# A change to a kernel

A Trainium2 kernel in Tile. Each change is traced through the code before it is run; then its result is given, and at the end why.

## The inputs

From the reference program:

~~~python
D_MODEL = 1024
BATCH = 1
SEQ = 256
DEPTH = 2
HEAD_DIM = 64
ATT_HEADS = D_MODEL // HEAD_DIM
ATT_WIDTH = ATT_HEADS * HEAD_DIM
ROT_DIM = HEAD_DIM // 4
ROPE_THETA = 500000.0
DILATED_PATTERNS = ((128, 1), (512, 4), (2048, 16))
MAX_REACH = 2048
Q_BLOCK = 128
SSM_WIDTH = D_MODEL // 2
SSM_GROUP = 16
SSM_GROUPS = SSM_WIDTH // SSM_GROUP
SSM_STATE = 64
POOL_WIDTH = 2 * D_MODEL
POOL_WINDOWS = (2, 4, 8, 16)
POOL_GROUP = POOL_WIDTH // len(POOL_WINDOWS)
EVEN_IN = 4 * ATT_WIDTH + 2 * SSM_WIDTH
EVEN_OUT = ATT_WIDTH + SSM_WIDTH
ODD_IN = 2 * POOL_WIDTH
N_EVEN = (DEPTH + 1) // 2
N_ODD = DEPTH // 2
RMS_EPS = 1e-6
RET_HEAD_DIM = 128
RET_WIDTH = D_MODEL // 2
RET_HEADS = RET_WIDTH // RET_HEAD_DIM
HGRN_HEAD_DIM = 128
HGRN_WIDTH = D_MODEL - RET_WIDTH
HGRN_HEADS = HGRN_WIDTH // HGRN_HEAD_DIM
MIX_WIDTH = RET_WIDTH + HGRN_WIDTH
IN_WIDTHS = [RET_WIDTH] * 4 + [HGRN_WIDTH] * 5
IN_COLS = sum(IN_WIDTHS)
RET_CHUNK = 128
HGRN_CHUNK = 64
ROPE_BASE = 10000.0
def setup_inputs(seed=0):
    out = dict(first_inputs(seed))
    for name, value in second_inputs(seed + 1).items():
        if name != "x":
            out[name + "_2"] = value
    return out
def setup_inputs(seed=0):
    import zlib
    import numpy as np
    out = dict(_drawn_inputs(seed))
    spreads = {}
    factors = {'ssm_a_re': 8.0,
     'ssm_glu_b': 5.917,
     'norm1_g_2': 2.822,
     'ret_norm_g_2': 6.363,
     'hgrn_norm_g_2': 6.573,
     'lower_bounds_2': 8.0,
     'norm2_g_2': 4.292,
     'final_norm_g_2': 2.832}
    for name, (base, spread) in spreads.items():
        noise = np.random.default_rng([zlib.crc32(name.encode()), seed]).standard_normal(out[name].shape)
        drawn = base * np.exp(spread * noise) if base else spread * noise
        out[name] = __import__('jax').numpy.asarray(drawn.astype(out[name].dtype))
    for name, factor in factors.items():
        out[name] = (out[name] * factor).astype(out[name].dtype)
    return out
~~~

## The kernel

This version passes the check below. Parts that the changes do not touch are left out, as marked.

~~~python
import math
from contextlib import ExitStack
import numpy as np
import concourse.bass as bass
import concourse.tile as tile
from concourse import mybir
from concourse._compat import with_exitstack
F32 = mybir.dt.float32
F32R = mybir.dt.float32r
BF16 = mybir.dt.bfloat16
I32 = mybir.dt.int32
U8 = mybir.dt.uint8
AF = mybir.ActivationFunctionType
OP = mybir.AluOpType
MAGIC = 12582912.0
EPS = 1e-6
D = 1024
T = 256
LEVELS = (1, 2, 4, 8, 16, 32, 64)
class Space:
    def __init__(self, *sizes):
        self.sizes = sizes
        self.log = []
        self.plan = None
        self.hook = None
        self.at = 0
    def event(self, *e):
        self.log.append(e)
    def take(self, n, region):
        k = self.at
        self.at += 1
        self.event("take", k, n, region)
        return k, (self.plan[0][k] if self.plan else 0)
    def give(self, k):
        self.event("give", k)
        if self.hook:
            self.hook()
    def place(self, order=(), size_of=None):
# ... lines 39 to 56 left out
        for r, size in enumerate(self.sizes):
            live, boxes = [], [(-1, -1, 0, 0)] + (gaps if r else [])
            for k, (t, n, reg) in take.items():
                if reg != r:
                    continue
                live = [x for x in live if x[2] > t]
                at = 0
                for a, b, _ in sorted(live):
                    if a - at >= n:
                        break
                    at = max(at, b)
                assert at + n <= size, ("no space", r, at + n)
                live.append((at, at + n, end.get(k, last)))
                addr[k] = at
                boxes.append((t, end.get(k, last), at, at + n))
            B.append(np.array(boxes, dtype=np.int64))
        waddr, when = {}, {}
        nxt = 0
        def room(r, n, t, d, grid):
            size = self.sizes[r]
            busy = sorted((x[2], x[3]) for x in B[r][(B[r][:, 0] < d) & (B[r][:, 1] > t)])
            spots = [size - n] + [a - n for a, _ in reversed(busy)]
            if grid:
                spots = list(range(size - n, -1, -BLOCK)) + (spots if grid == 1 else [])
            for a in spots:
                if 0 <= a <= size - n and not any(x < a + n and a < y for x, y in busy):
                    return a
            return None
        for t in range(last):
            while nxt < len(order):
                w = order[nxt]
                n, d = size_of(w), done[w]
                for r in range(len(self.sizes)):
                    spot = room(r, n, t, d, GRID.get(w[0], 0))
                    if spot is not None:
                        break
                else:
                    assert used[w] > t, ("weight does not fit", w)
                    break
                waddr[w] = (r, spot)
                when.setdefault(t, []).append(w)
                B[r] = np.vstack([B[r], [[t, d, spot, spot + n]]])
                nxt += 1
        return addr, waddr, when
class Buf:
    def __init__(self, space, region, ap, shape, dt):
        self.space, self.base = space, ap
        self.n = int(np.prod(shape))
        self.k, self.a = space.take(self.n, region)
        self.set(shape, dt)
    def set(self, shape, dt):
        self.ap = view(self.base[:, self.a:self.a + self.n], shape, dt)
    def __getitem__(self, k):
        return self.ap[k]
    def free(self):
        self.space.give(self.k)
def view(ap, shape, dt):
    if dt is not F32 and dt is not F32R:
        ap = ap.bitcast(dt)
    if len(shape) > 1:
        names = "abcdefg"[:len(shape)]
        ap = ap.rearrange("p (%s) -> p %s" % (" ".join(names), " ".join(names)),
                          **{k: s for k, s in zip(names[1:], shape[1:])})
    return ap
TUNE = dict(ssm=0.8, h0=0.55, h1=1.0, pr=0, pl=0, hg=2.0, rs=0.3, ro=1.0, pre=3)
KM = 2
BLOCK = 2048
GRID = dict(w_gate_2=2, w_up_2=2, w_down_2=2, w_out_2=2, even_w_in=1, even_w_out=1, odd_w_in=1, odd_w_out=1, w_in_2=1)
SLAB = 31 * 1024
RSLAB = 14 * 1024 + 512
@with_exitstack
def tile_net(ctx, tc, A, out, phases, space, rspace):
    nc = tc.nc
    const = ctx.enter_context(tc.tile_pool(name="const", bufs=1))
    rpool = ctx.enter_context(tc.tile_pool(name="rpool", bufs=1))
    small = ctx.enter_context(tc.tile_pool(name="small", bufs=4))
    psum = ctx.enter_context(tc.tile_pool(name="psum", bufs=4, space=bass.MemoryType.PSUM))
    slab = const.tile([128, SLAB], F32, name="slab")
    second = [None, 0]
    ring = []
    def second_is(dt):
        if dt is F32R and second[1] is not dt:
            second[:] = [rpool.tile([128, RSLAB], F32R, tag="second", name="rslab"), dt]
            ring[:] = [[Buf(rspace, 0, second[0], [512], F32R) for _ in range(4)] for _ in range(2)]
        elif dt is F32:
            for b in sum(ring, []):
                b.free()
            second[:] = [rpool.tile([128, RSLAB], F32, tag="second", name="mslab"), dt]
            space.event("open")
            pump()
    def act(shape, dt=F32):
        if dt is F32R:
            return Buf(rspace, 0, second[0], shape, dt)
        if second[1] is F32:
            return Buf(space, 1, second[0], shape, dt)
        return Buf(space, 0, slab, shape, dt)
    def mm():
        return psum.tile([128, 512], F32, tag="mm", name="mm", bufs=4)
    def ax():
        return psum.tile([128, 512], F32, tag="ax", name="ax", bufs=4)
    held = []
    def work(shape, dt=F32):
        b = act(shape, dt)
        held.append(b)
        return b.ap
    W = {}
    def w_src(item):
        name, idx, lay, r0, r1, c0, c1 = item
        a = A[name]
        if lay == "pack":
            return a
        for k in idx:
            a = a[k]
        if lay == "pk":
            return a.rearrange("(p k) f -> p k f", p=128)[:, r0:r1, c0:c1]
        if lay == "kp":
            return a.rearrange("(k p) f -> p k f", p=128)[:, r0:r1, c0:c1]
        return a.rearrange("g (k p) f -> p g k f", p=128)[:, r0:r1]
    def pump():
        if space.plan is None:
            return
        _, waddr, when = space.plan
        for t in sorted(when):
            if t >= len(space.log):
                break
            for item in when.pop(t):
                src = w_src(item)
                shape = list(src.shape[1:])
                n = int(np.prod(shape))
                r, a = waddr[item]
                W[item] = view((second[0] if r else slab)[:, a:a + n], shape, F32)
                nc.sync.dma_start(W[item], src)
    space.hook = pump
    def weight(item):
        space.event("use", item)
        if space.plan is None:
            src = w_src(item)
            shape = list(src.shape[1:])
            return view(slab[:, 0:int(np.prod(shape))], shape, F32)
        pump()
        return W[item]
    def done(item):
        space.event("done", item)
        pump()
    def pack(name, w=None):
        w = weight(pack_item(name)) if w is None else w
        r, at = {}, 0
        for nm, shape in PACKS[name][0]:
            n = int(np.prod(shape))
            r[nm] = view(w[:, at:at + n], list(shape), F32)
            at += n
        return r
    bg = []
    def strand(g, rate):
        bg.append([g, rate, 0.0])
    def tick():
        for b in list(bg):
            b[2] += b[1]
            while b[2] >= 1.0:
                b[2] -= 1.0
                try:
                    next(b[0])
                except StopIteration:
                    bg.remove(b)
                    break
    def drain(*gs):
        while bg:
            tick()
        for g in gs:
            for _ in g:
                pass
    cnt = [0]
    pre = []
    def presplit(ph):
        if ph not in phases:
            return
        item = FIRST[ph]
        w = weight(halves(item)[0])
        for j in range(TUNE["pre"]):
            pre.append(split_(w[:, j, :]))
    def split(w):
        if pre:
            return pre.pop(0)
        if TUNE["pr"]:
            with tc.high_priority(TUNE["pr"]):
                return split_(w)
        return split_(w)
    def split_(w):
        n = w.shape[-1]
        hi, lo = (r[cnt[0] % 4].ap for r in ring)
        nc.scalar.activation(hi, w, AF.Copy)
        cnt[0] += 1
        e = nc.gpsimd if TUNE["pl"] and cnt[0] % TUNE["pl"] == 0 else nc.vector
        e.tensor_tensor(lo, w, hi, op=OP.subtract)
        return hi, lo
    def proj_tok(w, ks, xs, ps, first, last):
        for j, k in enumerate(ks):
            hi, lo = split(w[:, j, :])
            for i in range(2):
                s = slice(i * 128, i * 128 + 128)
                st, sp = first and j == 0, last and j == len(ks) - 1
                nc.tensor.matmul(ps[i], lhsT=xs[0][:, k, s], rhs=hi, start=st, stop=False)
                nc.tensor.matmul(ps[i], lhsT=xs[1][:, k, s], rhs=hi, start=False, stop=False)
                nc.tensor.matmul(ps[i], lhsT=xs[0][:, k, s], rhs=lo, start=False, stop=sp)
            tick()
    def proj_T(w, ks, xs, ps, first=True, last=True):
        for j, k in enumerate(ks):
            hi, lo = split(w[:, j, :])
            for c in range(4):
                o = ps[c // 2].rearrange("p (a t) -> p a t", a=2)[:, c % 2, :]
                s = slice(c * 128, c * 128 + 128)
                st = first and j == 0 and c % 2 == 0
                sp = last and j == len(ks) - 1
                nc.tensor.matmul(o, lhsT=hi[:, s], rhs=xs[0][:, k, :], start=st, stop=False, skip_group_check=True)
                nc.tensor.matmul(o, lhsT=hi[:, s], rhs=xs[1][:, k, :], start=False, stop=False, skip_group_check=True)
                nc.tensor.matmul(o, lhsT=lo[:, s], rhs=xs[0][:, k, :], start=False, stop=sp, skip_group_check=True)
            tick()
    def halves(item):
        name, idx, lay, r0, r1, c0, c1 = item
        m = (r0 + r1) // 2
        return [(name, idx, lay, r0, m, c0, c1), (name, idx, lay, m, r1, c0, c1)]
    def dense_tok(item, xs):
        ps = [mm(), mm()]
        for n, h in enumerate(halves(item)):
            proj_tok(weight(h), range(h[3], h[4]), xs, ps, n == 0, n == 1)
            done(h)
        return ps
    def dense_T(item, xs, ps):
        for n, h in enumerate(halves(item)):
            proj_T(weight(h), range(h[3], h[4]), xs, ps, n == 0, n == 1)
            done(h)
        return ps
    def dense_rows(item, xs, k0, ps, first, last):
        two = halves(item)
        w = [weight(h) for h in two]
        def part(n, j, hf):
            proj_tok(w[n][:, j:j + 1, hf * 512:hf * 512 + 512], [k0 + 2 * n + j], xs, [ps[0][hf], ps[1][hf]],
                     first and n == 0 and j == 0, last and n == 1 and j == 1)
        if last:
            for m in range(8):
                part(m // 2 % 2, m % 2, m // 4)
            for h in two:
                done(h)
        else:
            for m in range(8):
                part(m // 4, m // 2 % 2, m % 2)
                if m % 4 == 3:
                    done(two[m // 4])
    def sink(n):
        return small.tile([128, n], BF16, tag="sink", name="sink", bufs=1)
    def rstd_from(ss, n, width):
        v = small.tile([128, n], F32, tag=f"rv{n}", name="rv")
        nc.vector.tensor_scalar(v, ss, 1.0 / width, EPS, op0=OP.mult, op1=OP.add)
        r = small.tile([128, n], F32, tag=f"rr{n}", name="rr")
        nc.gpsimd.tensor_tensor(r, v, mhalf[:, 0:1].to_broadcast([128, n]), op=OP.pow)
        return r
    stats = []
    def rstd_of(ss):
        v = small.tile([128, 2], F32, tag="rv2", name="rv")
        nc.vector.scalar_tensor_tensor(v, ss[:, 0:2], EPS, ss[:, 2:4], op0=OP.add, op1=OP.add)
        r = small.tile([128, 2], F32, tag="rr2", name="rr")
        nc.gpsimd.tensor_tensor(r, v, mhalf[:, 0:1].to_broadcast([128, 2]), op=OP.pow)
        return r
    def square(acc, d, dve=False):
        if dve:
            nc.vector.scalar_tensor_tensor(sink(512), d, 1.0 / D, d, op0=OP.mult, op1=OP.mult, accum_out=acc)
        else:
            nc.scalar.activation(sink(512), d, AF.Square, scale=1.0 / 32, accum_out=acc)
    def x_piece(i, h, dve=False):
        if not stats:
            stats.append(small.tile([128, 4], F32, tag="xss", name="xss"))
        square(stats[0][:, 2 * h + i:2 * h + i + 1], xr[:, i, 512 * h:512 * h + 512], dve)
    def x_stats():
        if not stats:
            for h in range(2):
                for i in range(2):
                    x_piece(i, h, i == 1)
        return rstd_of(stats.pop())
    def x_add(i, h, y):
        s = slice(512 * h, 512 * h + 512)
        nc.vector.tensor_tensor(xr[:, i, s], xr[:, i, s], y, op=OP.add)
        x_piece(i, h)
    def diag(r):
        dg = [small.tile([128, 128], F32, tag="diag", name="diag", bufs=2) for _ in range(2)]
        for i in range(2):
            nc.vector.tensor_scalar(dg[i], ident, r[:, i:i + 1], None, op0=OP.mult)
        return dg
    def turned(gain, dg):
        hi = act([8, 256], F32R)
        lo = act([8, 256], F32R)
        for g in range(4):
            p = ax().rearrange("p (a t) -> p a t", a=2)
            for a in range(2):
                k = 2 * g + a
                for i in range(2):
                    nc.tensor.matmul(p[:, a, i * 128:i * 128 + 128], lhsT=xr[:, i, 128 * k:128 * k + 128], rhs=dg[i],
                                     start=True, stop=True, skip_group_check=True)
            for a in range(2):
                k = 2 * g + a
                nc.scalar.activation(hi[:, k, :], p[:, a, :], AF.Copy, scale=gain[:, k:k + 1])
                nc.vector.scalar_tensor_tensor(lo[:, k, :], p[:, a, :], gain[:, k:k + 1], hi[:, k, :],
                                               op0=OP.mult, op1=OP.subtract)
        return hi, lo
    def norm_T(gain):
        return turned(gain, diag(x_stats()))
    def raw_T(gain):
        xs = turned(gain, (ident, ident))
        return xs, x_stats()
    def silu2(outp, ps, shape):
        b = act([512])
        t = b.ap
        tv = t if len(shape) == 1 else t.rearrange("p (a b) -> p a b", a=shape[0])
        nc.scalar.activation(tv, ps, AF.Tanh, scale=0.5)
        nc.vector.scalar_tensor_tensor(outp, tv, 1.0, ps, op0=OP.add, op1=OP.mult)
        b.free()
    def post_add(ps, row):
        ss = small.tile([128, 4], F32, tag="yss", name="yss")
        t = work([4, 512])
        for h in range(2):
            for i in range(2):
# ... lines 377 to 381 left out
        for h in range(2):
            for i in range(2):
                s = slice(512 * h, 512 * h + 512)
                nc.vector.scalar_tensor_tensor(xr[:, i, s], t[:, 2 * h + i], r[:, i:i + 1], xr[:, i, s],
                                               op0=OP.mult, op1=OP.add)
                x_piece(i, h)
    xr = const.tile([128, 2, D], F32, name="xr")
    nc.sync.dma_start(xr, A["x"][0].rearrange("(i p) d -> p i d", p=128))
    ident = const.tile([128, 128], F32, name="ident")
    nc.gpsimd.dma_start(ident, A["ident"])
    gtile = const.tile([128, PACKS["pG"][1]], F32, name="gtile")
    gains = pack("pG", gtile)
    ones = const.tile([128, 128], F32, name="ones")
    nc.gpsimd.memset(ones, 1.0)
    mhalf = const.tile([128, 1], F32, name="mhalf")
    nc.vector.memset(mhalf, -0.5)
    def phase_A():
        V, G, S = nc.vector, nc.gpsimd, nc.scalar
# ... lines 400 to 405 left out
        def s16():
            return work([16])
        def vexp(x):
            y, n, r, u, o = s16(), s16(), s16(), s16(), s16()
# ... lines 410 to 424 left out
        V.tensor_tensor(th, aim, dt, op=OP.mult)
        V.tensor_scalar(n, th, 1.0 / (2 * math.pi), MAGIC, op0=OP.mult, op1=OP.add)
        V.tensor_scalar(n, n, MAGIC, None, op0=OP.subtract)
# ... lines 428 to 433 left out
        phi, ph, pl = s16(), s16(), s16()
# ... lines 435 to 437 left out
        V.tensor_scalar(ph, phi, big, big, op0=OP.add, op1=OP.subtract)
        V.tensor_tensor(pl, phi, ph, op=OP.subtract)
        V.tensor_tensor(t0, are, dt, op=OP.mult)
        rho = vexp(t0)
        def sincos(so, co, f, tmp):
            S.activation(so, f, AF.Sin, scale=6.2831845)
            S.activation(tmp, f, AF.Abs)
            S.activation(co, tmp, AF.Sin, scale=-6.2831845, bias=hpi[:, 0:1])
        hpi = work([1])
        V.memset(hpi, math.pi / 2)
        def chunk(col):
            return ("even_w_in", (0,), "kp", 0, 8, col, col + 512)
# ... lines 450 to 456 left out
            def table1(ct):
                f0, f1 = act([4, 256]), act([4, 256])
                for jj in range(4):
                    S.activation(f0[:, jj], trow, AF.Copy, scale=ph[:, 4 * ct + jj:4 * ct + jj + 1])
                V.tensor_scalar(f1.ap, f0.ap, MAGIC, MAGIC, op0=OP.add, op1=OP.subtract)
                f0v, f1v = (x.ap.rearrange("p a t -> p (a t)") for x in (f0, f1))
                G.tensor_tensor(f0v, f0v, f1v, op=OP.subtract)
                G.tensor_tensor(f1.ap, trow[:, None, :].to_broadcast([128, 4, 256]),
                                pl[:, 4 * ct:4 * ct + 4, None].to_broadcast([128, 4, 256]), op=OP.mult)
                G.tensor_tensor(f0v, f0v, f1v, op=OP.add)
                tab[ct] = (f0, f1)
            def table2(ct):
                f0, f1 = tab[ct]
                f0v, f1v = (x.ap.rearrange("p a t -> p (a t)") for x in (f0, f1))
                V.tensor_scalar(f1.ap, f0.ap, MAGIC, MAGIC, op0=OP.add, op1=OP.subtract)
                G.tensor_tensor(f0v, f0v, f1v, op=OP.subtract)
            def table3(ct):
                f0, f1 = tab[ct]
                sn, cs = act([4, 256]), act([4, 256])
                sincos(sn.ap, cs.ap, f0.ap, f1.ap)
                f0.free()
                f1.free()
                bp = act([2, 4, 128])
                for m, b in enumerate((b_re, b_im)):
                    G.tensor_tensor(bp[:, m].rearrange("p j (h n) -> p (j h) n", h=2),
                                    b[:, ct, :][:, None, :].to_broadcast([128, 8, 64]),
                                    bmask[:, :, None].to_broadcast([128, 8, 64]), op=OP.mult)
                tab[ct] = (sn, cs, bp)
            def rot(ct, jj):
                sn, cs, _ = tab[ct]
                return (x[:, jj][:, None, :].to_broadcast([128, 2, 256]) for x in (cs, sn))
            def enter(ct, jj):
                pb = ax().rearrange("p (a t) -> p a t", a=2)
                for m in range(2):
                    nc.tensor.matmul(pb[:, m, :], lhsT=tab[ct][2][:, m, jj], rhs=uT[:, ct, :], start=True, stop=True,
                                     skip_group_check=True)
                cb, sb = rot(ct, jj)
                ra, rb = act([2, 256]), act([2, 256])
                V.tensor_tensor(ra.ap, pb, cb, op=OP.mult)
                V.tensor_tensor(rb.ap, pb, sb, op=OP.mult)
                G.tensor_tensor(ra[:, 0], ra[:, 0], rb[:, 1], op=OP.add)
                G.tensor_tensor(ra[:, 1], ra[:, 1], rb[:, 0], op=OP.subtract)
                pend[ct, jj] = (ra, rb)
# ... lines 500 to 619 left out
        def qk_chunk(c, isq, dst):
            col = (0 if isq else 1024) + 512 * c
            ps = dense_tok(chunk(col), xs)
            for i in range(2):
# ... lines 624 to 629 left out
                t = [small.tile([128, 8, 8], F32, tag=f"rp{m}", name=f"rp{m}", bufs=2) for m in range(4)]
# ... lines 631 to 641 left out
        def v_chunk(c, dst):
            col = 2048 + 512 * c
            ps = dense_tok(chunk(col), xs)
            for i in range(2):
                S.activation(dst[:, i], ps[i], AF.Copy, scale=0.5)
        def gT_chunk(col, dst):
            ps = dense_T(chunk(col), xs, [mm(), mm()])
            for a in range(2):
                silu2(dst[:, 2 * a:2 * a + 2, :], ps[a].rearrange("p (a t) -> p a t", a=2), [2])
        def heads(qT, kT, vt, sgT, mo):
            nb = k2["nbias"]
            sc, tr = {}, {}
            def scores(ct, hh):
# ... lines 655 to 657 left out
                st = small.tile([128, 6], F32, tag="hst", name="hst")
# ... lines 659 to 674 left out
            def turn(ct, hh):
                pt = ax()
                s = sc.pop((ct, hh))
                for m in range(3):
                    nc.tensor.transpose(pt[:, 128 * m:128 * m + 128], s[:, 128 * m:128 * m + 128], ident)
                s.free()
                s = act([384])
                S.activation(s.ap, pt[:, 0:384], AF.Copy)
                tr[ct, hh] = s
# ... lines 684 to 712 left out
        def group(c, rest):
            qT, kT = act([4, 256]), act([4, 256])
            qk_chunk(c, True, qT)
            qk_chunk(c, False, kT)
            vt = act([2, 512])
            v_chunk(c, vt)
            sgT = act([4, 256])
            gT_chunk(3072 + 512 * c, sgT)
            mo = (act([4, 256], F32R), act([4, 256], F32R))
            return heads(qT, kT, vt, sgT, mo), mo
# ... lines 723 to 745 left out
    def phase_B():
        V = nc.vector
# ... lines 748 to 753 left out
        def axs():
            return [ax(), ax()]
# ... lines 756 to 774 left out
        def out_mm(g, z):
            item = ("odd_w_out", (0,), "kp", 4 * g, 4 * g + 4, 0, 1024)
            dense_rows(item, z, 0, yp, g == 0, g == 3)
            z[0].free()
            z[1].free()
# ... lines 780 to 822 left out
    def phase_C(L):
        V, G = nc.vector, nc.gpsimd
# ... lines 825 to 829 left out
        rh = small.tile([128, 2], F32, tag="rh", name="rh")
        V.tensor_scalar(rh, rx, 0.5, None, op0=OP.mult)
        rhv = small.tile([128, 2], F32, tag="rhv", name="rhv")
# ... lines 833 to 846 left out
        def chunk(n):
            return ("w_in_2", (L,), "kp", 0, 8, 512 * n, 512 * n + 512)
        def tok(n):
            return dense_tok(chunk(n), xs)
        lfh, lfl, kTT = [], [], []
        for d, n in enumerate((5, 6)):
# ... lines 853 to 856 left out
            for i in range(2):
                nc.scalar.activation(kk[:, i], ps[i], AF.Tanh, scale=rh[:, i:i + 1])
                if L == 0:
                    nc.scalar.activation(e[:, i], ps[i], AF.Abs, scale=rx[:, i:i + 1])
                    V.tensor_scalar(z[:, i], ps[i], rx[:, i:i + 1], 0.0, op0=OP.mult, op1=OP.min)
                else:
                    V.tensor_scalar(e[:, i], ps[i], rx[:, i:i + 1], -44.0, op0=OP.mult, op1=OP.max)
            nc.scalar.activation(e.ap, e.ap, AF.Exp, scale=-1.0)
# ... lines 865 to 868 left out
            V.tensor_tensor(z.ap, z.ap, e.ap, op=OP.subtract)
            nc.scalar.activation(lh.ap, z.ap, AF.Copy)
            V.tensor_tensor(ll.ap, z.ap, lh.ap, op=OP.subtract)
            V.tensor_scalar(kk.ap, kk.ap, -0.5, 0.5, op0=OP.mult, op1=OP.add)
            if L:
                V.tensor_tensor(kk.ap, kk.ap, lb[:, None, :].to_broadcast([128, 2, 512]), op=OP.mult)
            for i in range(2):
                p = ax().rearrange("p (c t) -> p c t", c=4)
                for m in range(4):
                    nc.tensor.transpose(p[:, m, :], kk[:, i, m * 128:m * 128 + 128], ident)
                nc.scalar.activation(kt[:, :, i * 128:i * 128 + 128], p, AF.Copy)
            z.free()
            kk.free()
# ... lines 882 to 888 left out
        qTT = act([4, 256])
        ps = dense_T(chunk(4), xs, [mm(), mm()])
        pr = ax()
        dg = diag(rx)
        for i in range(2):
            nc.tensor.matmul(pr[:, 128 * i:128 * i + 128], lhsT=ones, rhs=dg[i], start=True, stop=True,
                             skip_group_check=True)
        rrow = act([256])
        nc.scalar.activation(rrow.ap, pr[:, 0:256], AF.Copy)
        for a in range(2):
            q = act([2, 256])
# ... lines 900 to 909 left out
        PT = [act([4, 256]) for _ in range(2)]
# ... lines 911 to 914 left out
        def hgrn():
            for i in range(2):
                zs = []
                for hp in range(2):
                    E = []
                    for m in range(4):
                        e = act([2, 512])
                        for hh in range(2):
                            h = 2 * hp + hh
                            lh, ll = (lfh[0], lfl[0]) if m < 2 else (lfh[1], lfl[1])
                            p = ax()
                            s = slice(h * 128, h * 128 + 128)
                            nc.tensor.matmul(p, lhsT=lh[:, i, s], rhs=mf[:, m, 64 * i:64 * i + 512], start=True, stop=False)
                            nc.tensor.matmul(p, lhsT=ll[:, i, s], rhs=mf[:, m, 64 * i:64 * i + 512], start=False, stop=True)
# ... lines 929 to 931 left out
                    zk, zq = act([2, 7, 128]), act([2, 7, 128])
                    hs = slice(2 * hp, 2 * hp + 2)
                    ts = slice(i * 128, i * 128 + 128)
                    for m, (src, dst, half) in enumerate(((kTT[0], zk, 0), (qTT, zq, 1), (kTT[1], zk, 1), (qTT, zq, 0))):
                        for l, B in enumerate(LEVELS):
# ... lines 937 to 940 left out
                        yield
                    zf, zb = (zk128, zq128) if i == 0 else (zq128, zk128)
                    sf, sb = (kTT[0], qTT) if i == 0 else (qTT, kTT[1])
                    for m in range(2):
                        tq = slice(i * 128 + 64 * m, i * 128 + 64 * m + 64)
                        G.tensor_tensor(zf[:, hs, tq], E[m][:, :, 448 * i:448 * i + 64], sf[:, hs, tq], op=OP.mult)
                        G.tensor_tensor(zb[:, hs, tq], E[2 + m][:, :, 448 * i:448 * i + 64], sb[:, hs, tq], op=OP.mult)
# ... lines 948 to 954 left out
                    for hh in range(2):
                        nc.tensor.matmul(p[:, 128 * hh:128 * hh + 128], lhsT=kd[:, hh], rhs=qTT[:, 2 * hp + hh, ts],
                                         start=True, stop=True, skip_group_check=True)
                    dst = PT[i][:, hs, ts]
                    nc.scalar.activation(dst, p[:, 0:256].rearrange("p (h t) -> p h t", h=2), AF.Copy)
                    kd.free()
                    for l in range(7):
                        p = ax()
                        for hh in range(2):
                            nc.tensor.matmul(p[:, 128 * hh:128 * hh + 128], lhsT=zk[:, hh, l], rhs=zq[:, hh, l],
                                             start=True, stop=True, skip_group_check=True)
                        V.copy_predicated(dst, mk.bitcast(I32)[:, l, :][:, None, :].to_broadcast([128, 2, 128]),
                                          p[:, 0:256].rearrange("p (h t) -> p h t", h=2))
# ... lines 968 to 974 left out
            for j in range(2):
                p = ax()
                for h in range(4):
                    o = 1 - j
                    nc.tensor.matmul(p[:, 128 * h:128 * h + 128], lhsT=zk128[:, h, j * 128:j * 128 + 128],
                                     rhs=zq128[:, h, o * 128:o * 128 + 128], start=True, stop=True,
                                     skip_group_check=True)
                nc.scalar.activation(PT[j][:, :, o * 128:o * 128 + 128], p.rearrange("p (h t) -> p h t", h=4), AF.Copy)
            yield
        def hgrn_out():
            for i in range(2):
                p = ax()
                for h in range(4):
                    s = slice(h * 128, h * 128 + 128)
                    for j in range(2):
                        nc.tensor.matmul(p[:, s], lhsT=PT[j][:, h, i * 128:i * 128 + 128], rhs=hv[:, j, s],
                                         start=(j == 0), stop=(j == 1), skip_group_check=True)
                ss = small.tile([128, 1], F32, tag="hss", name="hss")
                nc.scalar.activation(sink(512), p, AF.Square, accum_out=ss)
# ... lines 994 to 1000 left out
        def to_mix(a, i, c0, g):
# ... lines 1002 to 1004 left out
            p = ax().rearrange("p (c t) -> p c t", c=4)
            ts = slice(i * 128, i * 128 + 128)
            for m in range(4):
                nc.tensor.transpose(p[:, m, :], a[:, m * 128:m * 128 + 128], ident)
            b = act([4, 128])
            V.scalar_tensor_tensor(b.ap, p, 0.5, g[:, :, None].to_broadcast([128, 4, 128]), op0=OP.mult, op1=OP.mult)
            nc.scalar.activation(mxh[:, c0:c0 + 4, ts], b.ap, AF.Copy)
            V.tensor_tensor(mxl[:, c0:c0 + 4, ts], b.ap, mxh[:, c0:c0 + 4, ts], op=OP.subtract)
            b.free()
        def silu_tok(n, dst):
            ps = tok(n)
            for i in range(2):
                t = act([512])
                nc.scalar.activation(t.ap, ps[i], AF.Tanh, scale=rh[:, i:i + 1])
                V.scalar_tensor_tensor(dst[:, i], t.ap, 1.0, ps[i], op0=OP.add, op1=OP.mult)
                t.free()
        strand(hgrn(), TUNE["hg"])
        pvs = tok(7)
        for i in range(2):
            nc.scalar.activation(hv[:, i], pvs[i], AF.Copy, scale=rhv[:, i:i + 1])
        def rope(n):
            ps = tok(n)
            xT = act([4, 256])
            for i in range(2):
                a, b = act([512]), act([512])
                t, t2 = act([4, 64]), act([4, 64])
                nc.scalar.activation(a.ap, ps[i], AF.Copy, scale=rx[:, i:i + 1])
                av = a.ap.rearrange("p (h c d) -> p h c d", c=2, d=64)
                bv = b.ap.rearrange("p (h c d) -> p h c d", c=2, d=64)
# ... lines 1034 to 1042 left out
                for m in range(4):
                    nc.tensor.transpose(p[:, m, :], b[:, m * 128:m * 128 + 128], ident)
                nc.scalar.activation(xT[:, :, i * 128:i * 128 + 128], p, AF.Copy)
                for x in (t, t2, a, b):
                    x.free()
# ... lines 1048 to 1052 left out
        RP = []
        dec = pack(f"pD{L}")["decay"]
        def ret_scores():
            RP.extend(act([4, 256]) for _ in range(2))
            for h in range(4):
                p = ax().rearrange("p (j t) -> p j t", j=2)
                for j in range(2):
                    nc.tensor.matmul(p[:, j, :], lhsT=rT[1][:, h, j * 128:j * 128 + 128], rhs=rT[0][:, h, :],
                                     start=True, stop=True, skip_group_check=True)
                for j in range(2):
                    V.tensor_tensor(RP[j][:, h, :], p[:, j, :], dec[:, h, j, :], op=OP.mult)
# ... lines 1064 to 1067 left out
        def ret_out():
            for i in range(2):
                p = ax()
                for h in range(4):
                    s = slice(h * 128, h * 128 + 128)
                    for j in range(2):
                        nc.tensor.matmul(p[:, s], lhsT=RP[j][:, h, i * 128:i * 128 + 128], rhs=rv[:, j, s],
                                         start=(j == 0), stop=(j == 1), skip_group_check=True)
                ss = small.tile([128, 4], F32, tag="ss4", name="ss4")
                a = act([4, 128])
# ... lines 1078 to 1094 left out
        for i in range(2):
            nc.scalar.activation(rv[:, i], ps[i], AF.Copy, scale=rx[:, i:i + 1])
        strand(ret_out(), TUNE["ro"])
        silu_tok(8, sgh)
        xs[0].free()
        xs[1].free()
        drain(hgrn_out())
        for b in PT + RP + [hv, zk128, zq128, sgh, sgr, rv]:
            b.free()
        pump()
        ps = [[mm(), mm()], [mm(), mm()]]
        for k in range(2):
            item = ("w_out_2", (L,), "kp", 4 * k, 4 * k + 4, 0, 1024)
            dense_rows(item, mix, 4 * k, ps, k == 0, k == 1)
        mix[0].free()
        mix[1].free()
        for h in range(2):
            for i in range(2):
                x_add(i, h, ps[i][h])
    def phase_M(L):
        V, G = nc.vector, nc.gpsimd
        second_is(F32)
        gain, wr = gains[f"norm2_g{L}"], gains[f"w_router{L}"]
        i32, tri = gains["iota32"], gains["tri"]
        V.tensor_tensor(wr, wr, gains[f"norm2_r{L}"][:, :, None].to_broadcast([128, 8, 32]), op=OP.mult)
        xT = act([8, 256])
        pl = ax()
        def logits(k):
            c = slice(32 * (k % 4), 32 * (k % 4) + 32)
            nc.tensor.matmul(pl[c, 0:256], lhsT=wr[:, k, :], rhs=xT[:, k, :], start=(k < 4), stop=(k > 3),
                             skip_group_check=True)
        for g in range(4):
            p = mm().rearrange("p (a t) -> p a t", a=2)
            for a in range(2):
                for i in range(2):
                    k = 2 * g + a
                    nc.tensor.transpose(p[:, a, i * 128:i * 128 + 128], xr[:, i, 128 * k:128 * k + 128], ident)
            if g < 3:
                nc.scalar.activation(xT[:, 2 * g:2 * g + 2, :], p, AF.Copy)
            else:
                V.tensor_copy(xT[:, 2 * g:2 * g + 2, :], p)
            if g == 2:
                for k in range(4):
                    logits(k)
        for k in range(4, 8):
            logits(k)
        r = x_stats()
        xT.free()
        lg = work([256])
        V.tensor_copy(lg, pl[:, 0:256])
        pt = ax()
        for i in range(2):
            nc.tensor.matmul(pt[:, 16 * i:16 * i + 16], lhsT=lg[:, 128 * i:128 * i + 128], rhs=gains["join"],
                             start=True, stop=True, skip_group_check=True)
        ptv = pt[:, 0:32].rearrange("p (i e) -> p i e", i=2)
        mx = small.tile([128, 2], F32, tag="mx", name="mx")
        V.tensor_reduce(mx, ptv, axis=mybir.AxisListType.X, op=OP.max)
        V.scalar_tensor_tensor(mx, mx, -1.0, r, op0=OP.mult, op1=OP.mult)
        af = small.tile([128, 2, 16], F32, tag="af", name="af", bufs=1)
        sm = small.tile([128, 2], F32, tag="sm", name="sm")
        for i in range(2):
            nc.scalar.activation(af[:, i], ptv[:, i], AF.Exp, scale=r[:, i:i + 1], bias=mx[:, i:i + 1],
                                 accum_out=sm[:, i:i + 1])
        V.reciprocal(sm, sm)
        V.tensor_tensor(af, af, sm[:, :, None].to_broadcast([128, 2, 16]), op=OP.mult)
        pa = ax()
        for i in range(2):
            nc.tensor.transpose(pa[0:16, 128 * i:128 * i + 128], af[:, i], ident)
        at = work([256])[0:16]
        V.tensor_copy(at, pa[0:16, 0:256])
        wk = work([256])[0:16]
        src = at
        for k in range(4):
            m8 = small.tile([16, 8], F32, tag="m8", name="m8")
            V.max(out=m8, in_=src)
            V.match_replace(out=wk, in_to_replace=m8, in_values=src, imm_value=-1.0)
            src = wk
        pp = ax()
        for i in range(2):
            nc.tensor.transpose(pp[:, 16 * i:16 * i + 16], wk[:, 128 * i:128 * i + 128], ident[0:16, 0:16])
        sel = small.tile([128, 2, 16], F32, tag="sel", name="sel", bufs=1)
        V.tensor_scalar(sel, pp[:, 0:32].rearrange("p (i e) -> p i e", i=2), 0.0, None, op0=OP.is_lt)
        pc = ax()
        nc.tensor.matmul(pc[:, 0:32], lhsT=tri, rhs=sel.rearrange("p i e -> p (i e)"), start=True, stop=False,
                         skip_group_check=True)
        nc.tensor.matmul(pc[:, 16:32], lhsT=ones, rhs=sel[:, 0], start=False, stop=True, skip_group_check=True)
        pos = small.tile([128, 2, 16], F32, tag="pos", name="pos", bufs=1)
        V.tensor_tensor(pos, pc[:, 0:32].rearrange("p (i e) -> p i e", i=2), sel, op=OP.mult)
        xe = act([8, 512])
        def gather(gr, e0, e1, ks):
            n, m = 32 * (e1 - e0), len(ks)
            p = ax()
            for j, k in enumerate(ks):
                for i in range(2):
                    nc.tensor.matmul(p[:, n * j:n * j + n], lhsT=xr[:, i, k::8], rhs=gr[:, i, :],
                                     start=(i == 0), stop=(i == 1), skip_group_check=True)
            d = xe[:, ks[0]:ks[0] + m, 32 * e0:32 * e1]
            if m == 1 and ks[0] % 2:
                nc.scalar.activation(d[:, 0], p[:, 0:n], AF.Copy, scale=gain[:, ks[0]:ks[0] + 1])
            else:
                V.tensor_tensor(d, p[:, 0:n * m].rearrange("p (k c) -> p k c", k=m),
                                gain[:, ks[0]:ks[0] + m, None].to_broadcast([128, m, n]), op=OP.mult)
        g0 = act([2, 4, 32])
        V.tensor_tensor(g0.ap, pos[:, :, 0:4, None].to_broadcast([128, 2, 4, 32]),
                        i32[:, None, None, :].to_broadcast([128, 2, 4, 32]), op=OP.is_equal)
        V.tensor_tensor(g0.ap, g0.ap, r[:, :, None, None].to_broadcast([128, 2, 4, 32]), op=OP.mult)
        g0v = g0.ap.rearrange("p i e c -> p i (e c)")
        gather(g0v, 0, 4, range(0, 2))
        gather(g0v, 0, 4, range(2, 4))
        ohs = act([2, 16, 32])
        gr = act([2, 16, 32])
        af5 = small.tile([128, 2, 16], F32, tag="af5", name="af5", bufs=1)
        V.tensor_scalar(af5, af, 0.5, None, op0=OP.mult)
        for i in range(2):
            V.tensor_tensor(ohs[:, i], pos[:, i, :, None].to_broadcast([128, 16, 32]),
                            i32[:, None, :].to_broadcast([128, 16, 32]), op=OP.is_equal)
            G.tensor_tensor(gr[:, i], ohs[:, i], r[:, i:i + 1, None].to_broadcast([128, 16, 32]), op=OP.mult)
            G.tensor_tensor(ohs[:, i], ohs[:, i], af5[:, i, :, None].to_broadcast([128, 16, 32]), op=OP.mult)
        grv = gr.ap.rearrange("p i e c -> p i (e c)")
        yb = act([1024])
        G.memset(yb.ap, 0.0)
        y = None
        for e in range(16):
            es = slice(32 * e, 32 * e + 32)
            pgu = []
            for nm in ("w_gate_2", "w_up_2"):
                p = ax()
                for k0 in range(0, 8, KM):
                    if e == 0 and nm == "w_gate_2" and k0 < 4:
                        gather(g0v, 0, 4, range(k0 + 4, k0 + 6))
                    item = (nm, (L, e), "pk", k0, k0 + KM, 0, 1024)
                    w = weight(item)
                    for k in range(KM):
                        for c in range(4):
                            kk = k0 + k
                            nc.tensor.matmul(p[32 * c:32 * c + 32, 0:256], lhsT=xe[:, kk, es],
                                             rhs=w[:, k, 256 * c:256 * c + 256], start=(kk == 0), stop=(kk == 7),
                                             skip_group_check=True)
                    done(item)
                pgu.append(p)
            if e == 0:
                g0.free()
            if e == 2:
                for k in range(8):
                    gather(grv[:, :, 128:512], 4, 16, [k])
                gr.free()
            t, h = act([256]), act([256])
            nc.scalar.activation(t.ap, pgu[0][:, 0:256], AF.Tanh, scale=0.5)
            V.scalar_tensor_tensor(t.ap, t.ap, 1.0, pgu[0][:, 0:256], op0=OP.add, op1=OP.mult)
            V.tensor_tensor(h.ap, t.ap, pgu[1][:, 0:256], op=OP.mult)
            p = ax()
            for a in range(2):
                nc.tensor.transpose(p[:, 128 * a:128 * a + 128], h[:, 128 * a:128 * a + 128], ident)
            hT = act([2, 128])
            V.tensor_copy(hT.ap, p[:, 0:256].rearrange("p (a t) -> p a t", a=2))
            t.free()
            h.free()
            p = ax()
            for k0 in range(0, 8, KM):
                item = ("w_down_2", (L, e), "kp", k0, k0 + KM, 0, 1024)
                w = weight(item)
                for k in range(KM):
                    kf = k0 + k
                    cc, a = kf // 2, kf % 2
                    for c in range(4):
                        nc.tensor.matmul(p[32 * c:32 * c + 32, 0:256], lhsT=hT[:, a, 32 * cc:32 * cc + 32],
                                         rhs=w[:, k, 256 * c:256 * c + 256], start=(kf == 0), stop=(kf == 7),
                                         skip_group_check=True)
                done(item)
            hT.free()
            b = yb
            for c in range(4):
                q = slice(32 * c, 32 * c + 32)
                if c % 2:
                    nc.scalar.activation(b[q, 256 * c:256 * c + 256], p[q, 0:256], AF.Copy)
                else:
                    V.tensor_copy(b[q, 256 * c:256 * c + 256], p[q, 0:256])
            p = ax()
            for i in range(2):
                for c in range(4):
                    nc.tensor.matmul(p[32 * c:32 * c + 32, 128 * i:128 * i + 128], lhsT=ohs[:, i, e, :], rhs=ident,
                                     start=True, stop=True, skip_group_check=True)
            sT = act([256])
            nc.scalar.activation(sT.ap, p[:, 0:256], AF.Copy)
            if y is None:
                y = [[mm(), mm()], [mm(), mm()]]
            for i in range(2):
                for hf in range(2):
                    nc.tensor.matmul(y[i][hf], lhsT=sT[:, 128 * i:128 * i + 128], rhs=b[:, 512 * hf:512 * hf + 512],
                                     start=(e == 0), stop=(e == 15))
            sT.free()
        for hf in range(2):
            for i in range(2):
                x_add(i, hf, y[i][hf])
        for b in [yb, xe, ohs] + held:
            b.free()
        held[:] = []
        space.event("close")
    for ph in phases:
        pump()
        if ph == ("B" if "B" in phases else phases[0]):
            nc.scalar.dma_start(gtile, A["pG"])
        for b in held:
            b.free()
        held[:] = []
        if ph[0] in "ABC":
            second_is(F32R)
        if ph == "A":
            phase_A()
        elif ph == "B":
            phase_B()
        elif ph[0] == "C":
            phase_C(int(ph[1]))
        elif ph[0] == "M":
            phase_M(int(ph[1]))
        elif ph == "F":
            frow = pack("pF")["final_norm_g"]
            r = x_stats()
            for i in range(2):
                nc.vector.scalar_tensor_tensor(xr[:, i], xr[:, i], r[:, i:i + 1], frow, op0=OP.mult, op1=OP.mult)
                nc.sync.dma_start(out[0, i * 128:i * 128 + 128, :], xr[:, i])
            done(pack_item("pF"))
    if phases[-1] != "F":
        nc.sync.dma_start(out[0].rearrange("(i p) d -> p i d", p=128), xr)
def pack_item(name):
    return (name, (), "pack", 0, 0, 0, 0)
def _packs():
    p = {}
    p["pA"] = [("pre_norm0", (8,)), ("ssm_a_re", (16,)), ("ssm_a_im", (16,)), ("ssm_log_dt", (16,)), ("trow", (256,)),
               ("ssm_b_re", (4, 64)), ("ssm_b_im", (4, 64)), ("ssm_c_re", (16, 16)), ("ssm_c_im", (16, 16)),
               ("bmask", (8,)), ("ssm_d", (4,)), ("ssm_glu_b", (4,)), ("ropc", (2, 8)), ("rops", (2, 8))]
    p["pA2"] = [("nbias", (384,)), ("post_norm0", (1024,))]
    p["pB"] = [("pre_norm1", (8,)), ("pool_scale", (16,)), ("icnt", (4, 16)), ("post_norm1", (1024,))]
    for L in range(2):
        p[f"pE{L}"] = [("hmat", (4, 576))] + ([("lower0", (512,)), ("lower1", (512,))] if L else [])
        p[f"pH{L}"] = [("hmask", (7, 128))]
        p[f"pR{L}"] = [("rotc", (2, 64)), ("rots", (2, 64))]
        p[f"pD{L}"] = [("decay", (4, 2, 256))]
    p["pG"] = [("iota32", (32,)), ("tri", (128,)), ("join", (16,))]
    for L in range(2):
        p["pG"] += [(f"norm1_g{L}", (8,)), (f"ret_norm_g{L}", (4,)), (f"hgrn_norm_g{L}", (4,)),
                    (f"norm2_g{L}", (8,)), (f"norm2_r{L}", (8,)), (f"w_router{L}", (8, 32))]
    p["pF"] = [("final_norm_g", (1024,))]
    return {k: (v, sum(int(np.prod(s)) for _, s in v)) for k, v in p.items()}
PACKS = _packs()
# ... lines 1340 to 1370 left out
def _split_items(p):
    for ph in "ABC":
        for k in [k for k in p if k[0] == ph]:
            r = []
            for w in p[k]:
                name, idx, lay, r0, r1, c0, c1 = w
                if lay in ("pk", "kp") and name != "ssm_glu_w":
                    m = (r0 + r1) // 2
                    r += [(name, idx, lay, r0, m, c0, c1), (name, idx, lay, m, r1, c0, c1)]
                else:
                    r.append(w)
            p[k] = r
    return p
PLAN = _split_items(_plan())
FIRST = {"B": ("odd_w_in", (0,), "kp", 0, 8, 0, 512)}
FIRST.update({f"C{L}": ("w_in_2", (L,), "kp", 0, 8, 2560, 3072) for L in range(2)})
PHASES = ("A", "B", "C0", "M0", "C1", "M1", "F")
def w_floats(item):
    name, idx, lay, r0, r1, c0, c1 = item
    if lay == "pack":
        return PACKS[name][1]
    return (r1 - r0) * (2048 if lay == "g" else c1 - c0)
def build(nc, aps, out, phases):
    import concourse.bacc as bacc
    space = Space(SLAB, RSLAB)
    nc0 = bacc.Bacc("TRN2", target_bir_lowering=False, num_devices=1)
    aps0 = {k: nc0.dram_tensor(a.tensor.name, a.shape, F32, kind="ExternalInput").ap() for k, a in aps.items()}
    out0 = nc0.dram_tensor("out0", out.shape, F32, kind="ExternalOutput").ap()
    tc0 = tile.TileContext(nc0)
    tc0.__enter__()
    rspace = Space(RSLAB)
    tile_net(tc0, aps0, out0, phases, space, rspace)
    order = [w for ph in phases for w in PLAN[ph]]
    real, rreal = Space(SLAB, RSLAB), Space(RSLAB)
    real.plan = space.place(order, w_floats)
    rreal.plan = rspace.place()
    with tile.TileContext(nc) as tc:
        tile_net(tc, aps, out, phases, real, rreal)
def _constants():
# ... lines 1410 to 1418 left out
    def tiles(a):
        return np.ascontiguousarray(a.reshape(2, 128, -1).transpose(1, 0, 2))
# ... lines 1421 to 1441 left out
    for l, B in enumerate(LEVELS):
# ... lines 1443 to 1445 left out
        mid2 = (second // B) * B
        cs = slice(64 * l + 64, 64 * l + 128)
        hm[0, :, cs] = (r > first[None]) & (r < mid1[None])
        hm[1, :, cs] = (r >= mid2[None]) & (r <= second[None])
        hm[2, :, cs] = (r >= mid2[None]) & (r < second[None])
        hm[3, :, cs] = (r >= first[None]) & (r < mid1[None])
        same = (s[:, None] // (2 * B)) == (s[None, :] // (2 * B))
# ... lines 1453 to 1462 left out
def joined(a, name):
    return np.concatenate([a[k].reshape(128, -1) for k, _ in PACKS[name][0]], axis=1)
def _layout(inputs):
    a = {k: np.ascontiguousarray(v) for k, v in inputs.items()}
    def states(v):
        return np.ascontiguousarray(v[0].reshape(16, 2, 64).transpose(1, 2, 0).reshape(128, 16))
# ... lines 1469 to 1475 left out
    def every(v):
        return np.broadcast_to(v.reshape(1, -1), (128, v.size))
# ... lines 1478 to 1501 left out
def kernel(**inputs):
# ... lines 1503 to 1507 left out
    for name, a in arrays.items():
        feed[f"in_{name}_dram"] = a
        aps[name] = nc.dram_tensor(f"in_{name}_dram", a.shape, mybir.dt.from_np(a.dtype), kind="ExternalInput").ap()
    out = nc.dram_tensor("out_0_dram", (1, T, D), F32, kind="ExternalOutput").ap()
# ... lines 1512 to 1515 left out
~~~

## The check

Each version is built for the chip and then run in the instruction-level simulator with its race detector on. The run must end, and the outputs must be finite and agree with the reference within bounds. A version can fail by a data race, a semaphore race, a deadlock, NaN or inf, wrong values, a read of memory that it has not written, or a refusal by the build. The simulator fills memory that was never written with NaN and refuses most reads of bytes that still belong to an earlier tile. Tile gives a tile its slot at its first write; tiles of one tag take their slots in the order in which the code first writes them, while other ready work may be reordered; a deadlock over slots is found when the kernel is built. The race detector takes semaphore waits and drains, with what follows from them, as order. Queue order serves between TensorE's matmuls and transposes, except in the row-tile case below; on another engine it does not order a compute instruction's write after an earlier compute instruction's read, whatever the distance. It also counts as data races, when nothing orders them, two engines on one PSUM bank and 32-partition quadrant, reads included; two matmuls from different row tiles of one tiling mode into one bank and quadrant; and two Pool instructions in which different Q7 cores both read or both write the same 16 partitions, the cores being counted from each operand's start partition. A wait on an engine's compute instruction covers its earlier compute instructions. Most reads of SBUF or PSUM bytes last written under another tensor's name are refused, padding included.

## Change 1, to the kernel above

~~~diff
--- before.py
+++ after.py
@@ -122,8 +122,8 @@
 KM = 2
 BLOCK = 2048
 GRID = dict(w_gate_2=2, w_up_2=2, w_down_2=2, w_out_2=2, even_w_in=1, even_w_out=1, odd_w_in=1, odd_w_out=1, w_in_2=1)
-SLAB = 31 * 1024
-RSLAB = 14 * 1024 + 512
+SLAB = 32 * 1024 + 256
+RSLAB = 15 * 1024
 @with_exitstack
 def tile_net(ctx, tc, A, out, phases, space, rspace):
     nc = tc.nc
@@ -1140,12 +1140,13 @@
             logits(k)
         r = x_stats()
         xT.free()
-        lg = work([256])
-        V.tensor_copy(lg, pl[:, 0:256])
+        lg = act([256])
+        V.tensor_copy(lg.ap, pl[:, 0:256])
         pt = ax()
         for i in range(2):
             nc.tensor.matmul(pt[:, 16 * i:16 * i + 16], lhsT=lg[:, 128 * i:128 * i + 128], rhs=gains["join"],
                              start=True, stop=True, skip_group_check=True)
+        lg.free()
         ptv = pt[:, 0:32].rearrange("p (i e) -> p i e", i=2)
         mx = small.tile([128, 2], F32, tag="mx", name="mx")
         V.tensor_reduce(mx, ptv, axis=mybir.AxisListType.X, op=OP.max)
@@ -1160,9 +1161,9 @@
         pa = ax()
         for i in range(2):
             nc.tensor.transpose(pa[0:16, 128 * i:128 * i + 128], af[:, i], ident)
-        at = work([256])[0:16]
+        bufs = [act([256]) for _ in range(2)]
+        at, wk = (b[0:16] for b in bufs)
         V.tensor_copy(at, pa[0:16, 0:256])
-        wk = work([256])[0:16]
         src = at
         for k in range(4):
             m8 = small.tile([16, 8], F32, tag="m8", name="m8")
@@ -1172,6 +1173,8 @@
         pp = ax()
         for i in range(2):
             nc.tensor.transpose(pp[:, 16 * i:16 * i + 16], wk[:, 128 * i:128 * i + 128], ident[0:16, 0:16])
+        for b in bufs:
+            b.free()
         sel = small.tile([128, 2, 16], F32, tag="sel", name="sel", bufs=1)
         V.tensor_scalar(sel, pp[:, 0:32].rearrange("p (i e) -> p i e", i=2), 0.0, None, op0=OP.is_lt)
         pc = ax()
@@ -1211,8 +1214,6 @@
             G.tensor_tensor(gr[:, i], ohs[:, i], r[:, i:i + 1, None].to_broadcast([128, 16, 32]), op=OP.mult)
             G.tensor_tensor(ohs[:, i], ohs[:, i], af5[:, i, :, None].to_broadcast([128, 16, 32]), op=OP.mult)
         grv = gr.ap.rearrange("p i e c -> p i (e c)")
-        yb = act([1024])
-        G.memset(yb.ap, 0.0)
         y = None
         for e in range(16):
             es = slice(32 * e, 32 * e + 32)
@@ -1262,13 +1263,8 @@
                                          skip_group_check=True)
                 done(item)
             hT.free()
-            b = yb
-            for c in range(4):
-                q = slice(32 * c, 32 * c + 32)
-                if c % 2:
-                    nc.scalar.activation(b[q, 256 * c:256 * c + 256], p[q, 0:256], AF.Copy)
-                else:
-                    V.tensor_copy(b[q, 256 * c:256 * c + 256], p[q, 0:256])
+            yv = act([256])
+            V.tensor_copy(yv.ap, p[:, 0:256])
             p = ax()
             for i in range(2):
                 for c in range(4):
@@ -1277,18 +1273,22 @@
             sT = act([256])
             nc.scalar.activation(sT.ap, p[:, 0:256], AF.Copy)
             if y is None:
-                y = [[mm(), mm()], [mm(), mm()]]
-            for i in range(2):
-                for hf in range(2):
-                    nc.tensor.matmul(y[i][hf], lhsT=sT[:, 128 * i:128 * i + 128], rhs=b[:, 512 * hf:512 * hf + 512],
-                                     start=(e == 0), stop=(e == 15))
+                y = [mm() for _ in range(4)]
+            for c in range(4):
+                q = slice(32 * c, 32 * c + 32)
+                for i in range(2):
+                    nc.tensor.matmul(y[c][:, 256 * i:256 * i + 256], lhsT=sT[q, 128 * i:128 * i + 128], rhs=yv[q, :],
+                                     start=(e == 0 and i == 0), stop=(e == 15), skip_group_check=True)
+            yv.free()
             sT.free()
-        for hf in range(2):
-            for i in range(2):
-                x_add(i, hf, y[i][hf])
-        for b in [yb, xe, ohs] + held:
+        for c in range(4):
+            d = xr[:, :, 256 * c:256 * c + 256]
+            V.tensor_tensor(d, d, y[c].rearrange("p (i d) -> p i d", i=2), op=OP.add)
+            if c % 2:
+                for i in range(2):
+                    x_piece(i, c // 2)
+        for b in [xe, ohs]:
             b.free()
-        held[:] = []
         space.event("close")
     for ph in phases:
         pump()
~~~

### Trace

1. The diff, hunk by hunk.
 - Sizes: `SLAB` goes from 31744 to 33024 floats and `RSLAB` from 14848 to 15360. This touches tiles `slab`, `rslab` and `mslab`, and all three `Space(...)` sizes.
 - `lg`: `work([256])` becomes `act([256])`, with a free after the two `join` matmuls.
 - `at`, `wk`: two `act([256])` buffers, sliced to partitions 0:16.
 - Both are freed after the `pp` transposes.
 - `yb` and its Pool memset go.
 - Four quadrant copies become one `V.tensor_copy(yv.ap, p[:, 0:256])`.
 - `y` becomes four `mm()` banks indexed by c. Sixteen expert trips issue 8 matmuls each with K = 32 on partitions q, columns 256*i.
 - Tail: four adds into `xr[:, :, 256c:256c+256]`, with `x_piece` after odd c. The free list shrinks and the `held` reset goes.

2. Does the larger slab still fit in SBUF? Slabs: (33024 + 15360) * 4 = 193536 bytes. `xr` 8192, `ident` 512, `ones` 512, `mhalf` padded to 32. `gtile` holds 32+128+16 + 2*(8+4+4+8+8+256) = 752 floats, 3008 bytes. Sum 205792. The Trainium skill's SBUF page gives about 208 KiB usable, so about 7000 bytes are left for `small`.
 Printed tags of `small`, padded to 32 bytes: `sink` 1024; `diag` 2*512 = 1024; `rp0..3` 4*2*256 = 2048; `af`, `sel`, `pos`, `af5` 4*128 = 512. Four-slot tags of 128 bytes each: `rv2`, `rr2`, `xss`, `yss`, `rh`, `rhv`, `hst`, `mx`, `sm`, `m8`, `hss`, `ss4` = 1536. The printed sum is 6144. If `rstd_from` is called with n = 1 and n = 4, as `hss` and `ss4` suggest, four more tags add 512: 6656. The remainder is about 400 bytes. Left-out lines in `heads` and elsewhere may hold further small tags; they cannot be counted. On printed lines it fits, narrowly.

3. Does the placement still hold? For the expert weights (`GRID` 2), `room` tries `size - n` and then steps of 2048 downwards. Region 1: a 2048-float weight has spots 13312, 11264, ..., 1024, seven of them; at the old size 12800, ..., 512, also seven. Activations are laid from address 0, and phase M now holds 1024 (`yb`) plus 768 (`lg`, `at`, `wk`) fewer for most of its length, with a 256-float `yv` briefly. Both sizes only grow. `place` is partly left out, but its printed `no space` assert is loosened by more room, not tightened. The dry run and the real run call `act` and `free` in the same order, so indices k agree.

4. Is any early free too early? `lg` is last read by `lhsT=lg[:, 128 * i:...]` for i = 1, and `lg.free()` follows. `src = wk` is last used in `match_replace`; `wk[:, ...]` is last read by the two `pp` transposes, and then both buffers are freed. `Buf.__getitem__` makes `b[0:16]` and `lg[:, ...]` legal. `free` calls `pump`, which may emit a weight DMA over those bytes. That DMA is traced after the reads, on the same tile `mslab`, so the write-after-read edge is tracked and a semaphore generated.

5. Does `held` leak? No `work` call remains in the printed `phase_M`. The phase loop does `for b in held: b.free()` and `held[:] = []` before M, so the list is empty inside it. Everything of region 1 is given before `space.event("close")`: `xT`, `lg`, `bufs`, `g0` at e = 0, `gr` at e = 2, then `t`, `h`, `hT`, `yv`, `sT`, and finally `xe`, `ohs`.

6. Is `yv` fully written? For each c the down matmuls write `p[32 * c:32 * c + 32, 0:256]`, c = 0..3, so all 128 partitions and 256 columns hold data. One VectorE copy with one PSUM input, fp32, moves them to SBUF. The removed memset only served zeros in `yb`, which nothing now reads.

7. Is the product the same? `sT[32c + r, t]` is the weight of slot r for token t, repeated over c because `p[32 * c:...]` takes `ohs[:, i, e, :]` for each c. Old: `b` was block diagonal, so output column 256c + d summed only rows in q. New: `y[c][t, 256i + d] = sum over q of sT[q, 128i + t] * yv[q, d]`. Same sum, without the zero terms. At the tail, `d = xr[:, :, 256c:256c+256]` is [128, 2, 256] and `y[c]` viewed as (i d) is [128, 2, 256]. Token half and column match.

8. Are the operands of the K = 32 matmul legal? `lhsT` is [32, 128] and `rhs` is [32, 256], both starting at partition 32c. For c = 3 the start is 96. The Trainium skill's TensorE page admits row positions 0/32/64/96 and takes the row tile from the start partition of the SBUF operands. The output starts at partition 0 with 128 partitions and 256 fp32 columns, inside one bank.

9. Do different row tiles meet in one bank? Trip e = 0: c = 0 writes `y[0]` twice, c = 1 writes `y[1]` twice, c = 2 `y[2]`, c = 3 `y[3]`. Trips e = 7 and e = 15 do the same. The four `mm` tiles are four live banks, so bank c is touched only by row tile 32c. This is the case that would be a collision if the old indexing `y[i][hf]` had stayed; indexing by c closes it.

10. Are the accumulate bits right? e = 0, i = 0: `start=True` clears bank c over all four quadrants and writes columns 0:256. i = 1: `start=False` lands on columns 256:512 with clear bits, so it overwrites. e = 1 to 15: both halves have set bits and add. The order i = 0 before i = 1 is needed. Both come from one row tile, so TensorE queue order holds, and both become ready on the same writes of `sT` and `yv`. `skip_group_check=True` covers the two-range group.

11. Slots: the `mm` tag has 4. The four transpose tiles of the phase's start are evacuated into `xT` before `y` is first written. No `mm()` is asked for until the next phase, after the tail's reads. `ax` keeps the same count per expert.

12. WAR on `yv` and `sT`: next trip's `act` may reuse their bytes with V or ACT writes. Tile waits on the TensorE readers; the check says a wait on an engine's compute instruction covers its earlier compute instructions.

13. Tail: c = 0 and 1 add columns 0:512, then `x_piece(i, 0)` for both i; c = 2 and 3 then `x_piece(i, 1)`. Each square reads finished columns. `stats` gets columns 0..3 once each, the layout `rstd_of` adds. Each add has one PSUM input, and no TensorE write to `y` is pending since each read depends on the e = 15 matmul.

14. Weighing: no fault follows from printed lines. The riskiest new access is the row-tiled matmul into a shared accumulator, closed by `y[c]` giving each row tile its own bank and by `start=(e == 0 and i == 0)`. The remaining doubt is the SBUF total, with a few hundred bytes to spare before unseen small tags. The forecast is that the version passes.

Verdict before the run: it passes the check (chance of passing: 83 in 100).

### Result

The version passed the check.

## Why change 1 passed

A near version failed with a data race:

~~~text
PsumBankConflict: PSUM bank conflict (core 0): PE WRITE(mm_5549) and the earlier PE WRITE(mm_5549) both use PSUM bank 6, partitions 0-31, and nothing orders them: the earlier instruction is PE instruction #3200 and engine PE is only synchronized with PE instructions through #3196. PSUM collision: two Tensor Engine matmuls from different row tiles (stationary operands at SBUF partitions 0 and 32, tiling mode 32x128) write the same PSUM bank quadrant (partitions 0-127 and 0-127) without ordering. The PE array runs different row tiles of one tiling mode concurrently; on trn2 this is NRT error 1004 (PSUM_COLLISION) at 4 or more fp32 columns per matmul and silently wrong sums at 1-2 columns.
[cut]
~~~

From that version to this one:

~~~diff
--- before.py
+++ after.py
@@ -1274,17 +1274,18 @@
             nc.scalar.activation(sT.ap, p[:, 0:256], AF.Copy)
             if y is None:
-                y = [[mm(), mm()], [mm(), mm()]]
-            for hf in range(2):
+                y = [mm() for _ in range(4)]
+            for c in range(4):
+                q = slice(32 * c, 32 * c + 32)
                 for i in range(2):
-                    for a in range(2):
-                        q = slice(64 * hf + 32 * a, 64 * hf + 32 * a + 32)
-                        nc.tensor.matmul(y[i][hf][:, 256 * a:256 * a + 256], lhsT=sT[q, 128 * i:128 * i + 128],
-                                         rhs=yv[q, :], start=(e == 0 and a == 0), stop=(e == 15),
-                                         skip_group_check=True)
+                    nc.tensor.matmul(y[c][:, 256 * i:256 * i + 256], lhsT=sT[q, 128 * i:128 * i + 128], rhs=yv[q, :],
+                                     start=(e == 0 and i == 0), stop=(e == 15), skip_group_check=True)
             yv.free()
             sT.free()
-        for hf in range(2):
-            for i in range(2):
-                x_add(i, hf, y[i][hf])
+        for c in range(4):
+            d = xr[:, :, 256 * c:256 * c + 256]
+            V.tensor_tensor(d, d, y[c].rearrange("p (i d) -> p i d", i=2), op=OP.add)
+            if c % 2:
+                for i in range(2):
+                    x_piece(i, c // 2)
         for b in [xe, ohs]:
             b.free()
~~~

The change turns one K = 128 product per bank into K = 32 products whose operands start at partitions 0, 32, 64 and 96. Each is therefore its own row tile. The break would come if two of them wrote one PSUM bank with nothing between.

`y = [mm() for _ in range(4)]` with `y[c][:, 256 * i:256 * i + 256]` and `q = slice(32 * c, 32 * c + 32)` gives bank c row tile 32c only, in all 16 trips. Both token halves share that tile, so queue order serves for the accumulation.

The near version used `y[i][hf][:, 256 * a:256 * a + 256]` with `q = slice(64 * hf + 32 * a, ...)`. For hf = 0, both a = 0 and a = 1 wrote one bank from partitions 0 and 32. The message names exactly those partitions, one tile `mm_5549`, bank 6 and tiling mode 32x128. Disjoint columns did not help.

The deciding rule is the message's, and the Trainium skill's PSUM page agrees: row tiles of one mode may not write one bank and quadrant unordered. `start=(e == 0 and i == 0)` also holds, since the i = 1 product follows on the same row tile, meets cleared bits and overwrites.

On a chip. No chip run of this version is shown, and a pass in the simulator leaves that open.

The trace in hindsight. The forecast was right. Step 9 decided it: one row tile per bank, with the old indexing named as the collision, which the near run bears out. Step 10 closed the accumulate bits.

Step 1 is false in "all three `Space(...)` sizes": `build` makes four `Space` calls with six size arguments. Nothing rested on it.

Step 2 recounts correctly (205792, about 7000, 6656, about 400), but its margin assumed `rv` and `rr` tags and left unseen small tags open; step 3 rested partly on the left-out lines of `place`. The pass settles that the slabs fit and the weights are placed.

To carry over. When a matmul is cut into K = 32 pieces at different start partitions, list for each PSUM bank and quadrant the row tiles that write it: disjoint columns do not separate them, so two row tiles of one mode may not write one bank and quadrant without a wait or an explicit drain between them.
